# A change to a kernel

A Trainium2 kernel in raw Bass. Each change is traced through the code before it is run; then its result is given, and at the end why.

## The inputs

From the reference program:

~~~python
D_MODEL = 1024
BATCH = 1
SEQ = 256
DEPTH = 2
GRID_W = 64
CTX_LEN = 256
D_FF = 2816
CONV_WIDTH = 31
CONV_PAD = (CONV_WIDTH - 1) // 2
N_Q_HEADS = 16
N_KV_HEADS = 4
HEAD_DIM = 64
WINDOW = 128
BLOCK = 128
ROPE_BASE = 10000.0
NORM_EPS = 1e-6
N_MOD = 9
N_CONV_LAYERS = (DEPTH + 1) // 2
N_ATTN_LAYERS = DEPTH // 2
Q_DIM = N_Q_HEADS * HEAD_DIM
KV_DIM = N_KV_HEADS * HEAD_DIM
N_HEADS = D_MODEL // HEAD_DIM
MOBA_HEADS = N_HEADS // 2
DIL_HEADS = N_HEADS - MOBA_HEADS
MOBA_BLOCK = 256
MOBA_TOPK = 3
MOBA_QCHUNK = 16
DIL_PAIRS = ((128, 1), (512, 4), (2048, 16))
DIL_BLOCK = 128
NSA_HEADS = N_HEADS
NSA_GROUPS = 4
NSA_HPG = NSA_HEADS // NSA_GROUPS
NSA_CMP_LEN = 32
NSA_CMP_STRIDE = 16
NSA_CMP_HIDDEN = 2 * HEAD_DIM
NSA_SEL_BLOCK = 64
NSA_SEL_TOPN = 16
NSA_WINDOW = 512
NSA_WIN_BLOCK = 128
NSA_QCHUNK = 32
NSA_FORCE = 1.0e6
REL_BUCKETS = 32
REL_MAX_DIST = 2048
FFN_HIDDEN = -((-8 * D_MODEL) // (3 * 256)) * 256
PLE_DIM = 256
N_EVEN = (DEPTH + 1) // 2
def setup_inputs(seed=0):
    out = dict(first_inputs(seed))
    for name, value in second_inputs(seed + 1).items():
        if name != "x":
            out[name + "_2"] = value
    return out
def setup_inputs(seed=0):
    import zlib
    import numpy as np
    out = dict(_drawn_inputs(seed))
    spreads = {}
    factors = {'conv_pw1_b': 8.0,
     'conv_dw_b': 5.316,
     'conv_ln_b': 7.179,
     'conv_pw2_b': 4.038,
     'attn_sink': 8.0,
     'norm_mix_2': 8.0,
     'norm_ffn_2': 5.176,
     'norm_ple_2': 200.0,
     'qn_moba_2': 8.0,
     'kn_moba_2': 8.0,
     'qn_dil_2': 8.0,
     'kn_dil_2': 8.0,
     'qn_nsa_2': 8.0,
     'kn_cmp_2': 100.314,
     'kn_slc_2': 8.0,
     'kn_win_2': 8.0,
     'cmp_k_pos_2': 8.0,
     'cmp_k_b1_2': 64.0,
     'cmp_k_b2_2': 187.564,
     'cmp_v_pos_2': 24.371,
     'cmp_v_b1_2': 200.0,
     'cmp_v_b2_2': 64.0}
    for name, (base, spread) in spreads.items():
        noise = np.random.default_rng([zlib.crc32(name.encode()), seed]).standard_normal(out[name].shape)
        drawn = base * np.exp(spread * noise) if base else spread * noise
        out[name] = jnp.asarray(drawn.astype(out[name].dtype))
    for name, factor in factors.items():
        out[name] = (out[name] * factor).astype(out[name].dtype)
    return out
~~~

## The kernel

This version passes the check below. Parts that the changes do not touch are left out, as marked.

~~~python
from contextlib import ExitStack
import numpy as np
import concourse.bass as bass
from concourse import mybir
F32 = mybir.dt.float32
F32R = mybir.dt.float32r
ALU = mybir.AluOpType
ACT = mybir.ActivationFunctionType
AX = mybir.AxisListType
P = 128
D = 1024
DT = D // P
S = 256
HID = 2816
HT = HID // P
NH, HD, NKV = 16, 64, 4
SLAB_K, SLAB_N = 8, 256
SLAB = SLAB_K * SLAB_N
FIRST, SECOND = slice(0, SLAB // 2), slice(SLAB // 2, SLAB)
# ... lines 20 to 22 left out
EARLY, CHAIN = 2 * (CONV_W - 1), 5 * (CONV_W - 1)
BLOCK = 4
BLOCKS = -(-CONV_W // BLOCK)
# ... lines 26 to 31 stand in the diff
LOWEST = -3.0e38
def rel_bucket(dist):
    n = np.maximum(dist, 0)
    nf = np.maximum(n, 1).astype(np.float32)
    large = 16 + (np.log(nf / np.float32(16)) / np.float32(np.log(2048 / 16)) * 16).astype(np.int32)
# ... lines 37 to 50 left out
def rope_tables():
# ... lines 52 to 57 left out
    scale = HD ** -0.5
# ... lines 59 to 86 left out
VCOL = {}
_at = 0
for _name, _n in VECTORS:
    VCOL[_name] = _at
    _at += _n
NVEC = _at
NCONST = 4 * P + 2 * NCMP + 4
class Stage:
# ... lines 95 to 101 stand in the diff
    st = [Stage("start"), Stage("ada", 10)]
    both = 2 * S
    for layer in range(2):
        st += [Stage("mods", mod=0, layer=layer, gate=None if layer else False),
               Stage("norm", T=both, how="mod", mod=0)]
        st += ffn_stages(layer, both, ada=18 if layer else 22, mod=0)
        if layer == 0:
            st.insert(-1, Stage("mods", mod=0, layer=0, gate=True))
        st += [Stage("mods", mod=1, layer=layer),
               Stage("norm", T=both, how="mod", mod=1)]
        if layer == 1:
            st.insert(-1, Stage("mods", mod=2, layer=1))
        if layer == 0:
            st += [Stage("pw1", 8, T=both), Stage("conv"), Stage("pw2", 4, T=both, mod=1),
                   Stage("mods", mod=2, layer=0, gate=False),
                   Stage("norm", T=both, how="mod", mod=2),
                   Stage("up", 44, T=both, ada=22), Stage("mods", mod=2, layer=0, gate=True),
                   Stage("down", 12, T=both, mod=2)]
        else:
# ... lines 121 to 129 stand in the diff
            st += [Stage("qknorm", 6, gain=VCOL["qk_gain_nsa"]), Stage("nsakv", 5), Stage("cmp", 2),
                   Stage("att", what="nsa")]
        st += [Stage("wo", 4, T=S, mod=None),
               Stage("norm", T=S, how="gain", gain=VCOL["norm_ffn"] + DT * layer)]
        st += ffn_stages(layer, S)
        st.insert(-1, Stage("pleload", layer=layer))
        st += [Stage("pleproj", 1, layer=layer), Stage("norm", T=S, how="gain", gain=VCOL["norm_ple"] + DT * layer),
               Stage("plegate", 4, layer=layer)]
    st += [Stage("end")]
    for i, norm in enumerate(st):
# ... lines 140 to 147 left out
    made, before = 0, None
    for st in plan:
        st.made = made
        st.add0, st.up0, st.rs0 = at["add"], at["up"], at["rs"]
        st.n0, st.m0, st.g0, st.q0, st.qk0, st.att0 = at["n"], at["m"], at["g"], at["q"], at["qk"], at["att"]
        st.gp0, st.ple0 = at["gp"], at["ple"]
        st.u0, st.h0, st.sq0, st.sum0, st.std0 = at["u"], at["h"], at["sq"], at["sum"], at["std"]
# ... lines 155 to 184 left out
        if st.kind in ("down", "pw2", "wo", "ada"):
            at["sq"] += 4
            at["add"] += 4
        if st.kind in ("norm", "conv"):
# ... lines 189 to 192 left out
        if st.kind not in ("mods", "pleload", "pleproj"):
# ... lines 194 to 202 left out
class Steps:
    def __init__(self, eng, sem):
        self.eng, self.sem, self.n, self.dyn = eng, sem, 0, 0
    def done(self, ins):
        ins.then_inc(self.sem, 1)
        self.n += 1
        self.eng.wait_ge(self.sem, self.n + self.dyn)
# ... lines 210 to 222 left out
def build(nc, slabs_d, x_d, vec_d, const_d, w2_d, tab_d, hot_d, rope_d, mask_d, p_d, out_d, stop_after=None):
# ... lines 224 to 232 left out
    with ExitStack() as ctx:
        def sb(name, shape, dt=F32, where=ctx):
            return where.enter_context(nc.sbuf_tensor(name, shape, dt))
        def sem(name):
            return ctx.enter_context(nc.semaphore(name))
        x = sb("x", [P, DT, 2 * S])
        hhi = sb("hhi", [P, DT, 2 * S], F32R)
        hlo = sb("hlo", [P, DT, 2 * S], F32R)
# ... lines 241 to 244 left out
        vec = sb("vec", [P, NVEC])
        w2 = sb("w2", [P, 256])
        gate_sb = sb("gate_sb", [P, 2, 512])
        prod = sb("prod", [P, 2, 512])
        rs = sb("rs", [P, 2 * S])
# ... lines 250 to 255 left out
        eps = sb("eps", [P, 1])
        tab = sb("tab", [33, NH])
        gb = sb("gb", [P, DT, 2])
        junk = sb("junk", [P, 1])
# ... lines 260 to 265 stand in the diff
        with ExitStack() as first:
            hot = sb("hot", [33, 768], F32, first)
            lines = sb("line_rows", [NH, 768], F32, first)
# ... lines 269 to 311 left out
        ones = const[:, 2 * P:3 * P]
# ... lines 313 to 315 left out
        sq = gate_sb
        ub2 = ubuf[:, :, :, :].rearrange("p a s t -> p (a s) t")
        ub = prod[:, :, :].rearrange("p a (b c) -> p (a b) c", c=S)
        acc = ctx.enter_context(nc.psum_tensor("acc", [P, 2, 2, 512], F32))
        Mod = ctx.enter_context(nc.psum_tensor("Mod", [P, 512], F32))
        B = [Mod] + [ctx.enter_context(nc.psum_tensor(f"bank{i}", [P, 512], F32)) for i in (5, 6, 7)]
        sums = B[1]
# ... lines 323 to 335 left out
        eps_ready = sem("eps_ready")
        line_pe = sem("line_pe")
        c_ready = sem("c_ready")
        row_ready = sem("row_ready")
# ... lines 340 to 345 stand in the diff
        kd_act = sem("kd_act")
        sq_ready = sem("sq_ready")
        sq_added = sem("sq_added")
        sum_done = sem("sum_done")
        std_ready = sem("std_ready")
        rs_ready = sem("rs_ready")
        u_ready = sem("u_ready")
# ... lines 353 to 412 left out
        def raw_of(n, cols):
            return ada_raw[:, n - 2, cols] if 2 <= n < 2 + EXTRA else raw[:, n % 2, cols]
        def place(st, k):
            return (k // 2, k % 2) if st.items == 2 * DT else (k, 0)
        def conv_out(j):
            e = j - PE_TILES[0]
            return acc[:, e // 2, e % 2, :]
# ... lines 420 to 435 stand in the diff
            sp.dma_start(raw[:, 0, :], slabs_d[0]).then_inc(slab_landed[0], 16)
            sp.dma_start(raw[:, 1, :], slabs_d[1]).then_inc(slab_landed[1], 16)
# ... lines 438 to 457 left out
        @block.gpsimd
        def _(pool):
# ... lines 460 to 465 stand in the diff
            pool.sem_inc(s_free, 4)
            pool.sem_inc(pv_done, 2)
            pool.sem_inc(o_lo, 2)
            pool.sem_inc(pt_ready, 2)
            pool.sem_inc(t_ready, 4)
# ... lines 471 to 477 stand in the diff
            pool.dma_start(lines_d, lines[:, :]).then_inc(lines_done, 16)
            pool.wait_ge(lines_done, 16)
            def bias_rows(heads, kind):
                return bass.AP(skew_d.tensor, 384 * (2 * heads.start + kind) + 127,
                               [[2 * NH * 384 - 1, P], [768, len(heads)], [1, S]])
            def norm_share(st):
                x_final(pool, st)
                pool.wait_ge(rs_ready, st.rs0 + 1)
                for k in range(1, st.items, 2):
                    if k >= 4:
                        pool.wait_ge(h_ready, st.h0 + k - 3)
                    nc.gpsimd.tensor_tensor(ub[:, k % 4, :], x[:, k, 0:S], rs[:, 0:S], ALU.mult).then_inc(u_pool, 1)
            go, skewed = 0, False
            for st in plan:
                if st.kind == "norm" and st.shared:
                    norm_share(st)
                if st.kind == "down" and not skewed:
                    skewed = True
                    pool.wait_ge(slab_used, st.n0)
                    pool.dma_start(skew_d, bass.AP(lines_d.tensor, 0, [[0, P], [1, NH * 768]])).then_inc(skew_done, 16)
# ... lines 498 to 502 left out
                if st.kind == "qknorm":
                    go += 1
                    pool.wait_ge(pool_go, go)
                    ab = st.slabs == 8
                    pool.wait_ge(skew_done, 16)
                    pool.dma_start(bt[:, 0:8, :], bias_rows(range(0, 8), 0)).then_inc(bias_landed, 16)
                    pool.dma_start(bt[:, 8:16, :], bias_rows(range(8, 16), 1 if ab else 0)).then_inc(bias_landed, 16)
# ... lines 510 to 519 left out
                if st.kind == "pleload":
                    if st.layer:
                        pool.wait_ge(p_split, 2 * st.layer)
                    pool.dma_start(ptok[:, :, :], p_d[st.layer]).then_inc(p_landed, 16)
        @block.scalar
        def _(act):
            step = Steps(act, act_step)
            act.dma_start(vec[:, :], vec_d).then_inc(vec_landed, 16)
            act.dma_start(const[:, :], const_d).then_inc(const_landed, 16)
            act.dma_start(w2[:, :], w2_d).then_inc(const_landed, 16)
            def hi(n, i=0, per=0, halves=(0, 1)):
# ... lines 531 to 536 left out
                for half in halves:
                    cols, used, ready = ((FIRST, half_used, hi_half), (SECOND, slab_used, hi_ready))[half]
                    if n >= 2:
                        act.wait_ge(used, n - 1 + i * per)
                    nc.scalar.activation(whi[:, n % 2, cols], raw_of(n, cols), ACT.Copy).then_inc(ready, 1)
            spares = iter(range(32))
            def preload(func):
                at = next(spares)
# ... lines 545 to 551 stand in the diff
                hi(0)
                hi(1)
            def ada_row(n, q, i, per):
# ... lines 555 to 558 left out
                nc.scalar.activation(arow[at:at + 4, q // 2 % 2 if per == 0 else 0, :], B[2 + q % 2][0:4, 0:SLAB_N], ACT.Copy).then_inc(row_ready, 1)
            def squares(st, first, last):
                for c in range(first, last):
                    if c >= 2:
                        act.wait_ge(sum_done, st.sum0 + c - 1)
# ... lines 564 to 571 stand in the diff
                        hi(st.n0 + 2 * p + c + 2)
                        if p == 4 and c == 0:
                            root(opening)
                        ada_row(st.n0 + 2 * p + c, st.q0 + 2 * p + c, 0, 0)
                    if p in (1, 2):
                        act.wait_ge(x_landed, 16)
                        for g in (2 * p - 2, 2 * p - 1):
                            act.wait_ge(sq_added, st.add0 + g + 1)
                            nc.scalar.activation(sq[:, :, :], x[:, 2 * g:2 * g + 2, :], ACT.Square)\
                                .then_inc(sq_ready, 1)
            def up_late(st):
                n, m = st.n0, st.m0
                with act.Fori(0, 11) as i:
# ... lines 585 to 591 left out
                    nc.scalar.activation(ghi[:, bass.ds(2 * i, 2), 0:S], prod[:, :, 0:S], ACT.Copy).then_inc(g_hi, 1)
            def up(st):
# ... lines 594 to 596 left out
                both = st.ada // 2
                act.wait_ge(lines_done, 16)
                for first, count, per in ((0, both, 4), (both, 11 - both, 2)):
# ... lines 600 to 603 left out
                    with act.Fori(0, count) as i:
# ... lines 605 to 620 left out
                        nc.scalar.activation(ghi[:, bass.ds(2 * first + 2 * i, 2), 0:st.T], prod[:, :, 0:st.T],
                                             ACT.Copy).then_inc(g_hi, 1)
            def residual(st):
                ks = st.slabs // 4
                def half(i):
                    for c in range(2):
                        for kk in range(ks):
                            if kk == ks - 1:
                                m = st.m0 + c
                                act.wait_ge(acc_free[m % 2], freed(m) + i)
                                if st.feeds:
                                    for t in range(2):
                                        g = st.feeds.gain + 2 * c + t
                                        nc.scalar.activation(hhi[:, bass.ds(2 * c + t + 4 * i, 1), 0:S],
# ... lines 635 to 650 stand in the diff
                    root(st)
                    if plan[plan.index(st) + 1].kind == "plegate":
                        preload(ACT.Sigmoid)
                    return
                x_final(act, st)
                if st is not opening:
# ... lines 657 to 664 stand in the diff
                    elif k % 2:
                        act.wait_ge(u_pool, st.up0 + k // 2 + 1)
                    else:
                        act.wait_ge(u_ready, st.u0 + k // 2 + 1)
                    c, s = (k // 2, k % 2) if st.items == 2 * DT else (k, 0)
                    dst = hhi[:, c, S * s:S * s + S]
                    if st.how == "mod":
# ... lines 672 to 679 stand in the diff
            def first_tap(j):
                w, b = VCOL["dw_w"] + CONV_W * j, VCOL["dw_b"] + j
                nc.scalar.activation(v[:, j, :].rearrange("p (s t) -> p s t", s=2), ub2[:, 2 * j:2 * j + 2, 0:S],
                                     ACT.Identity, bias=vec[:, b:b + 1], scale=vec[:, w:w + 1]).then_inc(tap0_ready, 1)
            def u_high(j):
                e = 2 * (j - PE_TILES[0])
                nc.scalar.activation(uhi[:, e:e + 2, :], ub2[:, 2 * j:2 * j + 2, :], ACT.Copy).then_inc(u_split, 1)
            def gated(st, i):
                act.wait_ge(acc_free[(st.m0 + 1) % 2], freed(st.m0 + 1) + i)
            def diagonals(b):
# ... lines 690 to 692 left out
                for t in range(BLOCK * b, min(BLOCK * b + BLOCK, CONV_W)):
                    for e in range(len(PE_TILES)):
                        at = CONV_W * e + t
                        nc.scalar.activation(diag_hi[:, t % (2 * BLOCK), e, :], ident, ACT.Copy,
                                             scale=tap_hi[:, at:at + 1].bitcast(F32))
                        ins = nc.scalar.activation(diag_lo[:, t % (2 * BLOCK), e, :], ident, ACT.Copy,
                                                   scale=tap_lo[:, at:at + 1])
                ins.then_inc(diag_ready, 1)
            def pw1(st):
# ... lines 702 to 704 left out
                for i in range(4):
# ... lines 706 to 714 left out
                    for t in range(2):
                        at = VCOL["pw1_b"] + DT + t + 2 * i
                        ins = nc.scalar.activation(gate_sb[:, t, :], acc[:, st.m0 % 2, t, :], ACT.Sigmoid,
                                                   bias=vec[:, at:at + 1])
# ... lines 719 to 723 left out
            def conv(st):
# ... lines 725 to 730 left out
                for j in PE_TILES:
                    ins = nc.scalar.activation(v[:, j, :], conv_out(j), ACT.Identity,
                                               bias=vec[:, VCOL["dw_b"] + j:VCOL["dw_b"] + j + 1])
                    if j != PE_TILES[0]:
                        ins.then_inc(acc_free[(j - PE_TILES[0]) // 2], 1)
                for c in range(DT):
                    act.wait_ge(d_ready, c + 1)
                    if c >= 2:
                        act.wait_ge(sum_done, st.sum0 + c - 1)
                    nc.scalar.activation(sq[:, c % 2, :], v[:, c, :], ACT.Square).then_inc(sq_ready, 1)
                preload(ACT.Sqrt)
                act.wait_ge(sum_done, st.sum0 + 8)
                nc.scalar.activation(rs[:, :], sums[:, :], ACT.Sqrt, bias=eps[:, 0:1], scale=1.0 / D)\
                    .then_inc(std_ready, 1)
                preload(ACT.Silu)
                for c in range(DT):
# ... lines 747 to 749 left out
                    step.done(nc.scalar.activation(sq[:, c % 2, :], v[:, c, :], ACT.Silu,
                                                   bias=vec[:, VCOL["ln_b"] + c:VCOL["ln_b"] + c + 1]))
                    nc.scalar.activation(hhi[:, c, :], sq[:, c % 2, :], ACT.Copy).then_inc(h_hi, 1)
# ... lines 753 to 765 left out
            def qknorm(st):
                n, m = st.n0, st.m0
                with act.Fori(0, st.slabs // 2) as i:
# ... lines 769 to 774 left out
                    for c in range(2):
                        act.wait_ge(sum_done, st.sum0 + c + 1 + 2 * i)
                        act.wait_ge(qk_done, st.qk0 + c + 1 + 2 * i)
                        nc.scalar.activation(prod[:, c, :], B[1 + c][:, :], ACT.Sqrt, bias=eps[:, 0:1],
                                             scale=1.0 / HD).then_inc(std_ready, 1)
# ... lines 780 to 798 left out
            def cmp_(st):
                for kv in range(2):
                    act.wait_ge(cmp_dve, kv + 1)
                    nc.scalar.activation(bhi[:, kv], blk[:, kv], ACT.Copy).then_inc(blk_hi, 1)
# ... lines 803 to 811 left out
                step.done(nc.scalar.activation(kf, B[1][:, 0:64], ACT.Identity,
                                               bias=vec[:, VCOL["cmp_k_b2"]:VCOL["cmp_k_b2"] + 1]))
                nc.scalar.activation(kcsq[:, :], kf, ACT.Square).then_inc(cmp_act, 1)
# ... lines 815 to 820 left out
                for g in range(NKV):
                    act.wait_ge(cmp_pe, 8 + g)
                    nc.scalar.activation(PcT[:, g, :, :], B[1 + g % 2][:, 0:256], ACT.Copy).then_inc(cmp_act, 1)
# ... lines 824 to 837 left out
            def att(st):
# ... lines 839 to 841 left out
                def exps(u):
# ... lines 843 to 845 left out
                    for s in range(2 if st.what == "nsa" else 1):
                        ins = nc.scalar.activation(sc[:, u % 4, keys * s:keys * (s + 1)],
                                                   sc[:, u % 4, keys * s:keys * (s + 1)], ACT.Exp,
                                                   bias=sp[:, 2 + s:3 + s], accum_out=sp[:, 4 + s:5 + s])
# ... lines 850 to 865 left out
                def out_hi(pair):
                    act.wait_ge(pv_done, 2 + A0 + 4 * pair + 4)
                    nc.scalar.activation(ohi[:, pair, :], acc[:, pair % 2, 0, 0:S], ACT.Copy).then_inc(o_hi, 1)
                ab = st.what == "ab"
# ... lines 870 to 884 left out
            def pleload(st):
                act.wait_ge(p_landed, 16 * (st.layer + 1))
                nc.scalar.activation(phi, ptok[:, :, :], ACT.Copy).then_inc(p_split, 1)
# ... lines 888 to 909 left out
        def _(dve):
            step = Steps(dve, dve_step)
            def lo(n, i=0, per=0, halves=(0, 1)):
                if n >= NS:
                    return
                for half in halves:
                    cols, ready, low = ((FIRST, hi_half, lo_half), (SECOND, hi_ready, lo_ready))[half]
                    dve.wait_ge(ready, n + 1 + i * per)
                    nc.vector.tensor_tensor(wlo[:, n % 2, cols], raw_of(n, cols),
                                            whi[:, n % 2, cols].bitcast(F32), ALU.subtract).then_inc(low, 1)
            def let_pool_load():
                nc.vector.memset(junk[:, :], 0.0).then_inc(pool_go, 1)
            def start(st):
# ... lines 923 to 927 left out
                step.done(nc.vector.memset(prod[:, :, :], 0.0))
                for j in range(2):
                    dve.wait_ge(line_pe, j + 1)
                    nc.vector.tensor_copy(lines[:, 384 * j:384 * j + 384], acc[0:NH, 0, j, 0:384])\
                        .then_inc(lines_ready, 1)
# ... lines 933 to 938 stand in the diff
            def ada(st):
                for n in range(2, 12):
                    lo(n)
                    if n in (5, 7):
                        for g in (n - 5, n - 4):
                            dve.wait_ge(sq_ready, st.sq0 + g + 1)
                            dve.wait_ge(sq_added, st.add0 + g + 1)
                            nc.vector.tensor_tensor(prod[:, :, :], prod[:, :, :], sq[:, :, :], ALU.add)\
# ... lines 947 to 952 left out
            def mods(st, rows=None):
# ... lines 954 to 969 left out
                if gate is not False:
                    sums_of(mG[:, st.mod], first + 2 * DT)
                    if st.mod != 1:
                        step.done(nc.vector.tensor_scalar(mG[:, st.mod], mG[:, st.mod], 0.5, None, ALU.mult))
            def norm(st):
                if st.late:
                    inverse(st)
                    return
                x_final(dve, st)
                if st is not opening:
                    inverse(st)
                dve.wait_ge(rs_ready, st.rs0 + 1)
                def scaled(k):
                    scaled_row(nc.vector, st, k).then_inc(u_ready, 1)
                def low(k):
                    c, s = place(st, k)
                    cols = slice(S * s, S * s + S)
                    dve.wait_ge(h_hi, st.h0 + k + 1)
                    if st.how == "mod":
                        ins = nc.vector.scalar_tensor_tensor(hlo[:, c, cols], ub[:, k % 4, :],
# ... lines 990 to 1006 stand in the diff
                    low(k)
                    if k + 3 < st.items and (k % 2 or not st.shared):
                        if k:
                            dve.wait_ge(h_ready, st.h0 + k)
                        scaled(k + 3)
            def up_late(st):
                n, m = st.n0, st.m0
                a, b = acc[:, m % 2, :, 0:S], acc[:, (m + 1) % 2, :, 0:S]
                scale = across(rs[:, 0:S], 2)
                dve.wait_ge(rs_ready, st.rs0)
                with dve.Fori(0, 11) as i:
                    lo(n + 2, i, 2, (0,))
                    dve.wait_ge(slab_used, n + 1 + 2 * i)
                    nc.vector.tensor_tensor(gate_sb[:, :, 0:S], a, scale, ALU.mult).then_inc(acc_free[m % 2], 1)
# ... lines 1021 to 1023 left out
                    nc.vector.tensor_tensor(prod[:, :, S:2 * S], b, scale, ALU.mult).then_inc(acc_free[(m + 1) % 2], 1)
# ... lines 1025 to 1034 left out
            def up(st):
# ... lines 1036 to 1038 left out
                both = st.ada // 2
                for first, count, per in ((0, both, 4), (both, 11 - both, 2)):
# ... lines 1041 to 1044 left out
                    T = st.T
                    with dve.Fori(0, count) as i:
# ... lines 1047 to 1052 left out
                        nc.vector.tensor_tensor(prod[:, :, 0:T], gate_sb[:, :, 0:T], acc[:, (m + 1) % 2, :, 0:T],
                                                ALU.mult).then_inc(acc_free[(m + 1) % 2], 1)
                        lo(n + per + 1, i, per, (1,))
                        dve.wait_ge(g_hi, st.g0 + first + 1 + i)
                        tiles = bass.ds(2 * first + 2 * i, 2)
                        nc.vector.tensor_tensor(glo[:, tiles, 0:T], prod[:, :, 0:T],
                                                ghi[:, tiles, 0:T].bitcast(F32), ALU.subtract).then_inc(g_lo, 1)
            def residual(st):
# ... lines 1061 to 1068 stand in the diff
                    for c in range(DT):
                        for s in range(2):
                            ins = nc.vector.tensor_scalar(x[:, c, S * s:S * s + S], x[:, c, S * s:S * s + S],
                                                          gb[:, c, s:s + 1], None, ALU.add)
                    step.done(ins)
                def half(i):
                    for c in range(2):
                        m = st.m0 + c
                        for kk in range(ks):
                            n = st.n0 + ks * c + kk
                            if kk == ks - 1:
# ... lines 1080 to 1093 left out
                                if st.feeds:
                                    for t in range(2):
                                        tile = bass.ds(2 * c + t + 4 * i, 1)
                                        g = st.feeds.gain + 2 * c + t
                                        dve.wait_ge(h_hi, st.h0 + 2 * c + t + 1 + 4 * i)
                                        nc.vector.scalar_tensor_tensor(
                                            hlo[:, tile, 0:S], x[:, tile, 0:S], vec[:, bass.ds(g + 4 * i, 1)],
                                            hhi[:, tile, 0:S].bitcast(F32), ALU.mult, ALU.subtract)\
# ... lines 1102 to 1111 stand in the diff
                    with dve.Fori(0, 2) as i:
                        half(i)
            def chain(first, last):
                for i in range(first, last):
                    late = i >= EARLY
                    tiles = DVE_LATE if late else DVE_EARLY
                    at = i - EARLY if late else i
                    j, t = tiles[at % len(tiles)], 1 + at // len(tiles)
                    w = VCOL["dw_w"] + CONV_W * j + t
# ... lines 1121 to 1125 left out
                    nc.vector.scalar_tensor_tensor(tile, ub2[:, 2 * j:2 * j + 2, t:t + S], vec[:, w:w + 1], tile,
                                                   ALU.mult, ALU.add).then_inc(conv_dve, 1)
# ... lines 1128 to 1158 left out
            def conv(st):
# ... lines 1160 to 1164 left out
                for c in range(DT):
                    nc.vector.tensor_tensor(v[:, c, :], v[:, c, :], rs[:, :], ALU.subtract).then_inc(d_ready, 1)
                dve.wait_ge(std_ready, st.std0 + 1)
                step.done(nc.vector.reciprocal(rs[:, :], rs[:, :]))
                def scaled(c):
                    g = VCOL["ln_g"] + c
                    nc.vector.scalar_tensor_tensor(v[:, c, :], v[:, c, :], vec[:, g:g + 1], rs[:, :],
                                                   ALU.mult, ALU.mult).then_inc(u_ready, 1)
# ... lines 1173 to 1180 left out
            def qkv(st):
# ... lines 1182 to 1185 left out
                for j in range(5):
# ... lines 1187 to 1190 left out
                    nc.vector.tensor_tensor(tmp, B[1 + j % 2][:, :].rearrange("p (a b) -> p a b", a=2),
                                            across(sin, 2), ALU.mult).then_inc(rope_done, 1)
# ... lines 1193 to 1195 left out
            def qknorm(st):
# ... lines 1197 to 1199 left out
                with dve.Fori(0, loops) as i:
# ... lines 1201 to 1203 left out
                    for c in range(2):
                        dve.wait_ge(std_ready, st.std0 + c + 1 + 2 * i)
# ... lines 1206 to 1215 left out
            def late_head_norm(c):
                st = [s for s in plan if s.kind == "qknorm" and s.slabs == 8][0]
                dve.wait_ge(std_ready, st.std0 + c + 7)
# ... lines 1219 to 1227 left out
            def cmp_(st):
# ... lines 1229 to 1231 left out
                for kv in range(2):
# ... lines 1233 to 1237 left out
                    dst = blk[:, kv].rearrange("p l (t c) -> p l t c", t=NKV)[:, :, :, 0:NCMP]
                    nc.vector.tensor_tensor(dst, src, pos, ALU.add).then_inc(cmp_dve, 1)
# ... lines 1240 to 1248 left out
                nc.vector.scalar_tensor_tensor(kf, kf, vec[:, VCOL["kn_cmp"]:VCOL["kn_cmp"] + 1], kcr[:, :],
                                               ALU.mult, ALU.mult).then_inc(cmp_dve, 1)
# ... lines 1251 to 1264 left out
                for q, ncol in ((0, 7), (1, NCMP)):
# ... lines 1266 to 1272 left out
                    nc.vector.tensor_tensor(pc, pc, across(cst[:, 2, :], ncol, 2), ALU.mult).then_inc(cmp_dve, 1)
            def att(st):
# ... lines 1275 to 1291 left out
                def biased(u):
# ... lines 1293 to 1297 left out
                    bias = mask[:, q, :] if win else bt[:, u // 2, P * (1 - q):S]
# ... lines 1299 to 1312 left out
                def normalised(u):
# ... lines 1314 to 1324 left out
                    for s in range(w):
                        p = sc[:, b, keys * s:keys * s + keys]
                        ins = nc.vector.tensor_scalar(p, p, sp[:, 7 + s:8 + s], None, ALU.mult)
# ... lines 1328 to 1332 left out
                for u in range(LEAD):
                    biased(u)
                for u in range(UNITS):
# ... lines 1336 to 1341 stand in the diff
                        lo(st.n0 + u // 8 + 2, halves=(u % 8 // 6,))
                    if u % 4 == 2 and u > 4:
                        out_lo(u // 4 - 1)
                out_lo(DT - 1)
            def pleload(st):
                dve.wait_ge(p_split, 2 * st.layer + 1)
# ... lines 1348 to 1371 left out
        def _(pe):
# ... lines 1373 to 1424 left out
            def ada_slab(n, q, i, per):
                slab_there(n, i, per)
                for k in range(SLAB_K):
# ... lines 1428 to 1430 left out
                    cols = slice(k * SLAB_N, (k + 1) * SLAB_N)
# ... lines 1432 to 1435 left out
            def ada_turn(q, i, half=0):
                pe.wait_ge(row_ready, q + 2 + 2 * i)
                pair = Mod[:, bass.ds(4 * q + 8 * i, 8)].rearrange("p (a t s) -> p a t s", a=2, t=2)
# ... lines 1439 to 1442 left out
            def square_sums(st, first, last):
                for c in range(first, last):
                    pe.wait_ge(sq_ready, st.sq0 + c + 1)
                    nc.tensor.matmul(sums[:, 0:st.T], ones, sq[:, c % 2, 0:st.T], start=(c == 0), stop=(c == DT - 1))\
# ... lines 1447 to 1452 stand in the diff
            def ada(st):
                for n in range(st.slabs):
                    if n >= 2:
# ... lines 1456 to 1465 left out
            def norm(st):
# ... lines 1467 to 1474 left out
            def half_pair(st, c, n, m, i, per):
                slab_there(n, i, per)
                set_free(m, i, 2)
                tiles_of(n, m, (hhi, hlo), st.T, i, per, paced=st if c == 0 else None).then_inc(slab_used, 1)
            def up_late(st):
# ... lines 1480 to 1482 left out
                tiles_of(n, m, (hhi, hlo), S, paced=st, mid=st.norm).then_inc(slab_used, 1)
                half_pair(st, 1, n + 1, m + 1, 0, 2)
                with pe.Fori(0, 10) as i:
                    for c in range(2):
                        slab_there(n + 2 + c, i, 2)
                        set_free(m + 2 + c, i, 2)
                        tiles_of(n + 2 + c, m + c, (hhi, hlo), S, i, 2).then_inc(slab_used, 1)
            def up(st):
# ... lines 1491 to 1493 left out
                both = st.ada // 2
# ... lines 1495 to 1531 left out
            def conv(st):
# ... lines 1533 to 1555 left out
                for c in range(DT):
                    pe.wait_ge(sq_ready, st.sq0 + c + 1)
                    nc.tensor.matmul(sums[:, :], ones, sq[:, c % 2, :], start=(c == 0), stop=(c == DT - 1))\
                        .then_inc(sum_done, 1)
            def qkv(st):
# ... lines 1561 to 1569 left out
                for j in range(5):
# ... lines 1571 to 1574 left out
                    nc.tensor.matmul(B[1 + j % 2][:, :], rot, t, start=True, stop=True).then_inc(rot_done, 1)
            def qknorm(st):
                n, m = st.n0, st.m0
                with pe.Fori(0, st.slabs // 2) as i:
                    for c in range(2):
                        slab_there(n + c, i, 2)
                        set_free(m + c, i, 2)
                        tiles_of(n + c, m + c, (hhi, hlo), S, i, 2, paced=None if c else st).then_inc(slab_used, 1)
                    for c in range(2):
                        pe.wait_ge(acc_free[(m + c) % 2], freed(m + c) + i)
                        nc.tensor.matmul(B[1 + c][:, :], headones, sq[:, c, :], start=True, stop=True)\
                            .then_inc(sum_done, 1)
# ... lines 1587 to 1593 left out
            def cmp_(st):
# ... lines 1595 to 1616 left out
                nc.tensor.matmul(B[2][:, 0:64], headones, kcsq[:, :], start=True, stop=True).then_inc(cmp_pe, 1)
# ... lines 1618 to 1636 left out
            def att(st):
# ... lines 1638 to 1647 left out
                ab = st.what == "ab"
# ... lines 1649 to 1775 left out
    for layer in range(2):
# ... lines 1777 to 1786 left out
    for layer in range(2):
# ... lines 1788 to 1826 left out
    return np.concatenate([parts[n] for n, _ in VECTORS], 1)
# ... lines 1828 to 1847 left out
~~~

## The check

Each version is built for the chip and then run in the instruction-level simulator with its race detector on. The run must end, and the outputs must be finite and agree with the reference within bounds. A version can fail by a data race, a semaphore race, a deadlock, NaN or inf, wrong values, a read of memory that it has not written, or a refusal by the build. The simulator fills memory that was never written with NaN and refuses most reads of bytes that still belong to an earlier tile.

## Change 1, to the kernel above

~~~diff
--- before.py
+++ after.py
@@ -26,6 +26,7 @@
 SP_ = S + 2 * PAD
 NCMP = (S - 32) // 16 + 1
 EPS = 1e-6
+ROOT_EPS = float(np.float32(EPS ** 0.5))
 MASKED = -1.0e30
 UNITS = 2 * NH
 LEAD = 3
@@ -95,7 +96,7 @@
     def __init__(self, kind, slabs=0, T=S, mod=None, layer=0, ada=0, gate=None, how=None, gain=None, what=None):
         self.kind, self.slabs, self.T, self.mod, self.layer = kind, slabs, T, mod, layer
         self.ada, self.gate, self.how, self.gain, self.what = ada, gate, how, gain, what
-        self.late, self.feeds, self.norm = False, None, None
+        self.late, self.feeds, self.norm, self.both = False, None, None, False
 def ffn_stages(layer, tokens, ada=0, mod=None):
     return [Stage("up", 22 + ada, T=tokens, ada=ada), Stage("down", 12, T=tokens, mod=mod)]
 def make_plan():
@@ -121,9 +122,10 @@
             st += [Stage("qkv", 6), Stage("att", what="window"), Stage("wo", 4, T=S, mod=1),
                    Stage("norm", T=S, how="mod", mod=2)]
             st += ffn_stages(1, S, mod=2)
-    st += [Stage("norm", T=S, how="final")]
+    st[-1].both = True
     for layer in range(2):
         st += [Stage("norm", T=S, how="gain", gain=VCOL["norm_mix"] + DT * layer)]
+        st[-1].both = layer == 0
         if layer == 0:
             st += [Stage("qknorm", 8, gain=VCOL["qk_gain_ab"]), Stage("att", 4, what="ab")]
         else:
@@ -260,6 +262,8 @@
         junk_act = sb("junk_act", [P, 1])
         spare = sb("spare", [P, 32])
         ptok = sb("ptok", [P, 2, S])
+        eps_sq = sb("eps_sq", [P, 1])
+        two_gains = sb("two_gains", [P, DT])
         with ExitStack() as ffn:
             ghi = sb("ghi", [P, HT, 2 * S], F32R, ffn)
             glo = sb("glo", [P, HT, 2 * S], F32R, ffn)
@@ -340,6 +344,8 @@
         row_turned = sem("row_turned")
         ple_gate = sem("ple_gate")
         ple_added = sem("ple_added")
+        x_summed = sem("x_summed")
+        x_root = sem("x_root")
         silu_done = sem("silu_done")
         g_prod = sem("g_prod")
         kd_dve = sem("kd_dve")
@@ -420,16 +426,16 @@
         v_bank = acc[:, 0, 1, :]
         def turn_bank(st, u):
             return acc[:, 1, 1, :] if st.what == "ab" else acc[:, u % 2, 1, :]
+        def gain_of(st, c):
+            return two_gains[:, c:c + 1] if st.both else vec[:, st.gain + c:st.gain + c + 1]
         def scaled_row(engine, st, k):
             c, s = place(st, k)
             cols = slice(S * s, S * s + S)
             if st.how == "mod":
                 g = mA[:, st.mod, c, s:s + 1]
-            elif st.how == "gain":
-                g = vec[:, st.gain + c:st.gain + c + 1]
             else:
-                g = vec[:, VCOL["final_g"] + c:VCOL["final_g"] + c + 1]
-            dst = x[:, c, cols] if st.how == "final" else ub[:, k % 4, :]
+                g = gain_of(st, c)
+            dst = ub[:, k % 4, :]
             return engine.scalar_tensor_tensor(dst, x[:, c, cols], g, rs[:, cols], ALU.mult, ALU.mult)
         @block.sync
         def _(sp):
@@ -460,6 +466,7 @@
             nc.gpsimd.memset(eps[:, :], EPS).then_inc(eps_ready, 1)
             nc.gpsimd.memset(tab[:, :], 1.0).then_inc(eps_ready, 1)
             nc.gpsimd.memset(arow[:, :, :], 0.0).then_inc(eps_ready, 1)
+            nc.gpsimd.memset(eps_sq[:, :], EPS * EPS).then_inc(eps_ready, 1)
             pool.sem_inc(acc_free[0], 1)
             pool.sem_inc(acc_free[1], 1)
             pool.sem_inc(qk_done, 2)
@@ -471,7 +478,7 @@
             pool.sem_inc(g_lo, 1)
             pool.sem_inc(g_prod, 1)
             pool.sem_inc(sq_added, 1)
-            pool.wait_ge(eps_ready, 3)
+            pool.wait_ge(eps_ready, 4)
             pool.dma_start(tab[0:32, :], tab_d).then_inc(loaded, 16)
             pool.dma_start(hot[:, :], hot_d).then_inc(loaded, 16)
             pool.wait_ge(lines_ready, 2)
@@ -545,7 +552,7 @@
                 nc.scalar.activation(spare[:, at:at + 1], eps[:, :], func)
             def start(st):
                 act.wait_ge(vec_landed, 16)
-                act.wait_ge(eps_ready, 3)
+                act.wait_ge(eps_ready, 4)
                 step.done(nc.scalar.activation(cs[:, :, 0], vec[:, VCOL["c"]:VCOL["c"] + DT], ACT.Silu))
                 step.done(nc.scalar.activation(cs[:, :, 1], vec[:, VCOL["c_ctx"]:VCOL["c_ctx"] + DT], ACT.Silu))
                 nc.scalar.activation(c4[:, :, 0:2], cs[:, :, :], ACT.Copy).then_inc(c_ready, 1)
@@ -564,8 +571,12 @@
                     nc.scalar.activation(sq[:, c % 2, 0:st.T], x[:, c, 0:st.T], ACT.Square).then_inc(sq_ready, 1)
             def root(st):
                 act.wait_ge(sum_done, st.sum0 + (1 if st.summed else DT))
-                nc.scalar.activation(rs[:, 0:st.T], sums[:, 0:st.T], ACT.Sqrt, bias=eps[:, 0:1], scale=1.0 / D)\
-                    .then_inc(std_ready, 1)
+                nc.scalar.activation(rs[:, 0:st.T], sums[:, 0:st.T], ACT.Sqrt,
+                                     bias=(eps_sq if st.both else eps)[:, 0:1], scale=1.0 / D).then_inc(std_ready, 1)
+                if st.both:
+                    act.wait_ge(x_summed, 1)
+                    nc.scalar.activation(rs[:, S:2 * S], B[2][:, 0:S], ACT.Sqrt, bias=eps[:, 0:1],
+                                         scale=1.0 / (D * ROOT_EPS * ROOT_EPS)).then_inc(x_root, 1)
             def ada(st):
                 for p in range(st.slabs // 2):
                     for c in range(2):
@@ -635,16 +646,21 @@
                                                              x[:, bass.ds(2 * c + t + 4 * i, 1), 0:S], ACT.Copy,
                                                              scale=vec[:, bass.ds(g + 4 * i, 1)]).then_inc(h_hi, 1)
                                 act.wait_ge(sq_added, st.add0 + c + 1 + 2 * i)
-                                nc.scalar.activation(sq[:, :, 0:st.T], x[:, bass.ds(2 * c + 4 * i, 2), 0:st.T],
-                                                     ACT.Square).then_inc(sq_ready, 1)
+                                ins = nc.scalar.activation(sq[:, :, 0:st.T], x[:, bass.ds(2 * c + 4 * i, 2), 0:st.T],
+                                                           ACT.Square, scale=ROOT_EPS if st.both else 1.0)
+                                for t in range(2) if st.both else ():
+                                    g = VCOL["final_g"] + 2 * c + t + 4 * i
+                                    ins = nc.scalar.activation(sq[:, t, S:2 * S], x[:, 2 * c + t + 4 * i, 0:S],
+                                                               ACT.Square, scale=vec[:, g:g + 1])
+                                ins.then_inc(sq_ready, 1)
                             hi(st.n0 + 2 + ks * c + kk, i, 2 * ks)
-                if st.feeds:
+                if st.feeds or st.both:
                     half(0)
                     half(1)
                 else:
                     with act.Fori(0, 2) as i:
                         half(i)
-                if st.feeds:
+                if st.feeds or st.both:
                     preload(ACT.Sqrt)
             def norm(st):
                 if st.late:
@@ -657,8 +673,6 @@
                     if not st.summed:
                         squares(st, 0, DT)
                     root(st)
-                if st.how == "final":
-                    return
                 for k in range(st.items):
                     if not st.shared:
                         act.wait_ge(u_ready, st.u0 + k + 1)
@@ -672,8 +686,7 @@
                         ins = nc.scalar.activation(dst, ub[:, k % 4, :], ACT.Identity,
                                                    bias=mB[:, st.mod, c, s:s + 1])
                     elif k % 2:
-                        ins = nc.scalar.activation(dst, ub[:, k % 4, :], ACT.Copy,
-                                                   scale=vec[:, st.gain + c:st.gain + c + 1])
+                        ins = nc.scalar.activation(dst, ub[:, k % 4, :], ACT.Copy, scale=gain_of(st, c))
                     else:
                         ins = nc.scalar.activation(dst, ub[:, k % 4, :], ACT.Copy)
                     ins.then_inc(h_hi, 1)
@@ -933,6 +946,8 @@
                 dve.wait_ge(vec_landed, 16)
                 for col in (VCOL["qk_gain_ab"], VCOL["qk_gain_nsa"]):
                     nc.vector.tensor_scalar(vec[:, col:col + 4], vec[:, col:col + 4], HD ** -0.5, None, ALU.mult)
+                f, g = VCOL["final_g"], VCOL["norm_mix"]
+                step.done(nc.vector.tensor_tensor(two_gains[:, :], vec[:, f:f + DT], vec[:, g:g + DT], ALU.mult))
             def inverse(st):
                 dve.wait_ge(std_ready, st.std0 + 1)
                 nc.vector.reciprocal(rs[:, 0:st.T], rs[:, 0:st.T]).then_inc(rs_ready, 1)
@@ -990,17 +1005,12 @@
                                                              mB[:, st.mod, c, s:s + 1],
                                                              hhi[:, c, cols].bitcast(F32), ALU.add, ALU.subtract)
                     elif k % 2:
-                        g = st.gain + c
-                        ins = nc.vector.scalar_tensor_tensor(hlo[:, c, cols], ub[:, k % 4, :], vec[:, g:g + 1],
+                        ins = nc.vector.scalar_tensor_tensor(hlo[:, c, cols], ub[:, k % 4, :], gain_of(st, c),
                                                              hhi[:, c, cols].bitcast(F32), ALU.mult, ALU.subtract)
                     else:
                         ins = nc.vector.tensor_tensor(hlo[:, c, cols], ub[:, k % 4, :],
                                                       hhi[:, c, cols].bitcast(F32), ALU.subtract)
                     ins.then_inc(h_ready, 1)
-                if st.how == "final":
-                    for k in range(st.items):
-                        scaled(k)
-                    return
                 for k in (0, 2) if st.shared else (0, 1, 2):
                     scaled(k)
                 for k in range(st.items):
@@ -1061,8 +1071,9 @@
                 ks = st.slabs // 4
                 xf = x[:, :, :].rearrange("p a b -> p (a b)")
                 mGf = mG[:, :, :, :].rearrange("p a b c -> p (a b c)")
+                wide = 2 * S if st.both else st.T
                 dve.wait_ge(g_lo, st.g0 + 1)
-                step.done(nc.vector.memset(prod[:, :, 0:st.T], 0.0))
+                step.done(nc.vector.memset(prod[:, :, 0:wide], 0.0))
                 if st.kind == "pw2":
                     b2 = VCOL["pw2_b"]
                     step.done(nc.vector.tensor_tensor(gb[:, :, :], mG[:, 1], across(vec[:, b2:b2 + DT], 2, 2), ALU.mult))
@@ -1102,10 +1113,10 @@
                                             .then_inc(h_ready, 1)
                                 dve.wait_ge(sq_ready, st.sq0 + c + 1 + 2 * i)
                                 dve.wait_ge(sq_added, st.add0 + c + 1 + 2 * i)
-                                nc.vector.tensor_tensor(prod[:, :, 0:st.T], prod[:, :, 0:st.T], sq[:, :, 0:st.T],
+                                nc.vector.tensor_tensor(prod[:, :, 0:wide], prod[:, :, 0:wide], sq[:, :, 0:wide],
                                                         ALU.add).then_inc(sq_added, 1)
                             lo(n + 2, i, 2 * ks)
-                if st.feeds:
+                if st.feeds or st.both:
                     half(0)
                     half(1)
                 else:
@@ -1336,6 +1347,13 @@
                     normalised(u)
                     if u + LEAD < UNITS:
                         biased(u + LEAD)
+                    if st.what == "ab" and u == 6:
+                        dve.wait_ge(x_root, 1)
+                        step.done(nc.vector.reciprocal(rs[:, S:2 * S], rs[:, S:2 * S]))
+                    if st.what == "ab" and 8 <= u < 16:
+                        c, g = u - 8, VCOL["final_g"] + u - 8
+                        step.done(nc.vector.scalar_tensor_tensor(x[:, c, 0:S], x[:, c, 0:S], vec[:, g:g + 1],
+                                                                 rs[:, S:2 * S], ALU.mult, ALU.mult))
                     if st.what == "ab" and u in (1, 4):
                         late_head_norm(u // 4)
                     if st.what == "ab" and u % 8 in (3, 6):
@@ -1447,6 +1465,17 @@
                         .then_inc(sum_done, 1)
             def added_sums(st):
                 pe.wait_ge(sq_added, st.add0 + 1)
+                if st.both:
+                    for c in range(2):
+                        nc.tensor.matmul(sums[:, 0:S], ones, prod[:, c, S:2 * S], start=(c == 0), stop=False)
+                    for c in range(2):
+                        ins = nc.tensor.matmul(sums[:, 0:S], ones, prod[:, c, 0:S], start=False,
+                                               stop=(c == 1))
+                    ins.then_inc(sum_done, 1)
+                    for c in range(2):
+                        ins = nc.tensor.matmul(B[2][:, 0:S], ones, prod[:, c, 0:S], start=(c == 0), stop=(c == 1))
+                    ins.then_inc(x_summed, 1)
+                    return
                 for c in range(2):
                     ins = nc.tensor.matmul(sums[:, 0:st.T], ones, prod[:, c, 0:st.T], start=(c == 0), stop=(c == 1))
                 ins.then_inc(sum_done, 1)
~~~

### Trace

1. The hunks in order:
   - `ROOT_EPS` is added, the square root of EPS.
   - `Stage` gains `both`.
   - The plan drops the `final` norm and marks the preceding `down` and the layer-0 `norm_mix` norm as `both`.
   - New SBUF: `eps_sq` [P,1] and `two_gains` [P,DT], 36 bytes per partition.
   - New semaphores: `x_summed` and `x_root`.
   - `gain_of` and `scaled_row` choose `two_gains`; the destination is now always `ub`.
   - Pool sets `eps_sq`, and the `eps_ready` target goes from 3 to 4.
   - ACT `root` writes `rs[:, S:2S]` from `B[2]`.
   - ACT `residual` writes both halves of `sq`.
   - DVE `start` writes `two_gains`, and DVE `residual` sums over `wide`.
   - DVE `att` rewrites `x` for u = 8..15.
   - PE `added_sums` makes four matmuls into `sums` (B[1]) and two into B[2].

2. Arithmetic. With r = mean(x²)+eps, the final norm gives y = x·gf/√r. Its following norm is x·gf·g/√(mean(x²gf²) + eps·r), and eps·r = eps·mean(x²) + eps². The low half of `sq` holds (ROOT_EPS·x)² and the high half (gf·x)². Both are summed in `sums`, scaled by 1/D, with bias `eps_sq` = 1e-12. That matches. B[2] holds eps·Σx² and is scaled by `1.0 / (D * ROOT_EPS * ROOT_EPS)` with bias eps, which gives r. The algebra closes.

3. Plan. The `st[-1].both = True` line follows the layer loop, whose last addition is `ffn_stages(1, S, mod=2)`, so st[-1] is its `down`. Next, st[-1] is the new norm, `both` for layer 0 only. The lines that set `summed`, `shared`, `late` and `feeds` are left out. The diff routes this norm's odd tiles through `gain_of` in ACT `norm`, which fits an ordinary shared norm after a summed residual.

4. Are the new constants written before they are read? `two_gains` is written in DVE `start` after `vec_landed` and closed by `step.done`; the first ACT read comes many stages later, behind DVE increments. `eps_sq` is the fourth `eps_ready` increment, and ACT and Pool wait for 4. Both close.

5. ACT residual, trips i = 0 and 1, c = 0 and 1. The wait `sq_added >= add0 + c + 1 + 2*i` protects `sq`. Three Squares follow: one over [P,2,256], then t = 0 and t = 1 into columns 256..511. Only the last carries `sq_ready`. The Trainium skill gives ScalarE a strict FIFO queue, and `diagonals` also signals a group through its last instruction. DVE adds `prod[:, :, 0:512]` after `sq_ready`. Its memset covers 512 columns too, so no unset word enters. Every count stays at one per pair. Closed.

6. PE `added_sums`. The wait is `sq_added >= add0 + 1`; any increments supplied by an outer caller are not printed, and the old path had the same wait. Matmuls 1 and 2 read `prod[:, 0, 256:512]` and `prod[:, 1, 256:512]`. Matmuls 3 and 4 read `prod[:, 0, 0:256]` and `prod[:, 1, 0:256]`; matmul 4 increments `sum_done`. Matmuls 5 and 6 read those same low halves again into B[2], and matmul 6 increments `x_summed`. The flags start each group once, in separate banks, so accumulation is sound.

7. Can anything overwrite `prod` before matmuls 5 and 6 have read it? The alias is `ub = prod[:, :, :].rearrange("p a (b c) -> p (a b) c", c=S)`. With S = 256, ub[0] is prod[:,0,0:256], ub[1] is prod[:,0,256:512], ub[2] is prod[:,1,0:256] and ub[3] is prod[:,1,256:512]. The norm that follows uses `ub` as scratch.

8. Tracing that norm's first writes:
   - ACT `root` waits for `sum_done` at sum0+1, which matmul 4 supplies. It writes `rs[:, 0:S]` and increments `std_ready`.
   - Only after that does ACT wait for `x_summed`.
   - DVE `inverse` waits for `std_ready` alone, takes the reciprocal and increments `rs_ready`.
   - DVE waits for `rs_ready` and issues `scaled(0)` and `scaled(2)`, into ub[0] and ub[2].

   Those are exactly the bytes that matmuls 5 and 6 read. `sum_done` precedes both matmuls, so it orders nothing about them.

9. Does another wait close this? `x_final(dve, st)` is left out in body, but it concerns the finality of `x`, which DVE itself finishes; `x_summed` is new, and the diff's only waiter for it is ACT. The first ACT increment after that wait is `x_root`, whose only waiter is DVE in `att`. The next is `h_hi`, awaited in `low(0)`, which comes after `scaled(0)` and `scaled(2)`. No printed edge covers the gap. In the old code every read of `prod` preceded `sum_done`. On Pool's side, ub[1] and ub[3] are the high halves, read by matmuls 1 and 2 before `sum_done`, so those writes are ordered.

10. How close is it in time? Matmuls 5 and 6 are fp32 over 256 columns. Against them stand one ACT Sqrt over 256 elements and one DVE reciprocal. On a usual schedule the matmuls probably end first, so the values may come out right. The accesses nevertheless have no ordering, and the check includes a race detector.

11. B[2] reuse: `qknorm` on PE writes `B[1 + c]`, B[2] included. Its first tiles are paced by the norm's high and low parts; ACT issues those after the B[2] Sqrt, in its FIFO. This closes as far as the pacing is visible.

12. DVE `att`: u = 6 waits for `x_root` and inverts `rs[:, 256:512]`; u = 8..15 write x tiles 0..7, each closed by `step.done`. Pool's reads of x ended before DVE's `low(7)`, through `u_pool`, then ACT's `h_hi`. ACT's Squares of x ended at `sq_ready`. The output projection adds to x only after `att`. Closed.

13. Weighing. Algebra, counters, initialisation and the late rewrite of `x` close. What remains is an unordered write after read on `prod`: matmuls 5 and 6 against `scaled(0)` and `scaled(2)`. It holds in program order whatever the timing, and the forecast is that the race detector reports it; a detector that only sees overlap in time might let it through.

Verdict before the run: it fails with a data race (chance of passing: 17 in 100).

### Result

The version failed with a data race.

~~~text
RaceCondition: Single-core race (core 0)
WRITE(prod) without proper synchronization with prior op READ(prod) which is PE instruction #9271, but this WRITE is only synchronized with PE instructions through #9270.
Prior Instruction I-10694 :  PE Matmult out=[dt.float32@bank6_set:[[512, 128], [1, 256]]] in=[dt.float32@prod_set:[[1024, 128], [1, 256]], dt.float32@const_set+256:[[546, 128], [1, 128]]] start_tensor_calc=True stop_tensor_calc=False tile_size=(128, 128) tile_position=(0, 0) 
Current Instruction I-5380 : DVE TensorScalarPtr wait:S[rs_ready]>=7 out=[dt.float32@prod_set:[[1024, 128], [1, 256]]] in=[dt.float32@x_set:[[4096, 128], [1, 256]], dt.float32@two_gains_set:[[8, 128], [1, 1]], dt.float32@rs_set:[[512, 128], [1, 256]]] op0=AluOpType.mult reverse0=False op1=AluOpType.mult reverse1=False apply_transpose=False is_tensor_scalar_addr=False is_scalar_tensor_tensor=True is_tensor_tensor_scan=False negate_second_output=False  update:S[u_ready]++1
~~~

## Trying a fix

Step 8 found it. READ #9271, into `bank6_set` with start True and stop False, is matmul 5; the WRITE after `rs_ready` 7 is `scaled(0)`. Moving matmuls 5 and 6 ahead of the `sum_done` increment covers every `prod` read, for DVE and Pool alike.

~~~diff
--- before.py
+++ after.py
@@ -1468,4 +1468,7 @@
                 if st.both:
                     for c in range(2):
+                        ins = nc.tensor.matmul(B[2][:, 0:S], ones, prod[:, c, 0:S], start=(c == 0), stop=(c == 1))
+                    ins.then_inc(x_summed, 1)
+                    for c in range(2):
                         nc.tensor.matmul(sums[:, 0:S], ones, prod[:, c, S:2 * S], start=(c == 0), stop=False)
                     for c in range(2):
@@ -1473,7 +1476,4 @@
                                                stop=(c == 1))
                     ins.then_inc(sum_done, 1)
-                    for c in range(2):
-                        ins = nc.tensor.matmul(B[2][:, 0:S], ones, prod[:, c, 0:S], start=(c == 0), stop=(c == 1))
-                    ins.then_inc(x_summed, 1)
                     return
                 for c in range(2):
~~~

Matmuls complete in program order, so `sum_done` on the last of the six now covers all reads of `prod`. `std_ready` and `rs_ready` carry that order to DVE and Pool. Counts, banks and start flags stay the same, and ACT's wait on `x_summed` is already met. The main risk is a second fault, hidden until now, in the late rewrite of `x` or in left-out uses of `rs`. Chance of passing: 83 in 100.

The patched version passed the check.

The run confirms the reordering: `sum_done` now follows every read of `prod`, which cures the fault, though the patched version was not run on a chip. It also makes ACT's first Sqrt wait for the `B[2]` matmuls. Moving ACT's `x_summed` wait ahead of that Sqrt in `root` would also order the writes. The hidden second fault that the forecast feared did not appear.

## Why change 1 failed

Engines are ordered only through semaphores, as the Trainium skill's overview has it, and as the message shows, a semaphore covers the instruction that raises it and what that engine finished before, nothing issued later. Before the change `sum_done` sat on the last matmul that read `prod`, so the chain to DVE and Pool covered every read. A chip has the same missing order and could corrupt `B[2]`; whether the write would win there is not run.

The trace in hindsight. The forecast was right, and steps 7 to 9 decided it. One detail is false: step 11 says that ACT issues the norm's low parts, but DVE issues them in `low(k)`, after its wait on `h_hi`; the order that the step draws still holds. Step 10's guess that the matmuls "probably end first" remains untested. Step 13's doubt about a detector that only sees overlap is settled: the report compares synchronisation counts. Steps 3, 6, 9 and 11 rested partly on left-out lines; the patched version settles for this check that the plan, the values and the reuse of `B[2]` hold.

To carry over. When a change adds readers of a buffer after the instruction whose semaphore released it, check every later writer, aliases included, for a wait that covers the new last reader; a wait on another engine helps only a writer that waits, directly or through a chain of other engines' waits and signals, for a signal which that engine raises after that wait.
